# RG-LRU gate matmuls repacked as two 64-row halves, with a partition-swapped gate bias and a tunable delay in the RMS statistic

A Trainium2 kernel in Tile, reviewed for correctness before it was run.

## The reference

~~~python
import math
import jax, jax.numpy as jnp
from jax import lax
import numpy as np
D_MODEL = 1024
BATCH = 1
SEQ = 1024
DEPTH = 1
DEC_BATCH = 8
DEC_SEQ = 8
PAST_LEN = 8192
PAGE_SIZE = 128
PLE_DIM = 256
D_LRU = D_MODEL
LRU_BLOCKS = 16
LRU_BLOCK = D_LRU // LRU_BLOCKS
LRU_CONV = 4
LRU_C = 8.0
RET_HEADS = 8
RET_DK = 64
RET_DV = 128
RET_CHUNK = 128
ROPE_BASE = 10000.0
D_FF = 3 * D_MODEL
FFN_CONV = 3
EPS = 1e-6
IN_SPLITS = (D_LRU, D_LRU, RET_HEADS * RET_DK, RET_HEADS * RET_DK,
             RET_HEADS * RET_DV, RET_HEADS * RET_DV, D_MODEL, D_MODEL)
D_IN = 2 * D_LRU + 2 * RET_HEADS * RET_DK + 2 * RET_HEADS * RET_DV + 2 * D_MODEL
kernel_name = 'hybrid_rglru_retention_convffn_step'
def _rmsnorm(x, g):
    xf = x.astype(jnp.float32)
    y = xf * lax.rsqrt(jnp.mean(xf * xf, axis=-1, keepdims=True) + EPS)
    return (y * g.astype(jnp.float32)).astype(x.dtype)
def _causal_dwconv(x, buf, w, b):
    width = w.shape[0]
    L = x.shape[1]
    xc = jnp.concatenate([buf.astype(x.dtype), x], axis=1)
    y = sum((xc[:, j:j + L] * w[j] for j in range(width)), b.astype(x.dtype))
    return y, xc[:, xc.shape[1] - (width - 1):]
def _rglru(x, h0, w_r, b_r, w_i, b_i, lam):
    B, L, C = x.shape
    xb = x.reshape(B, L, LRU_BLOCKS, LRU_BLOCK)
    r = jax.nn.sigmoid((jnp.einsum('blgi,gij->blgj', xb, w_r).reshape(B, L, C) + b_r).astype(jnp.float32))
    ig = jax.nn.sigmoid((jnp.einsum('blgi,gij->blgj', xb, w_i).reshape(B, L, C) + b_i).astype(jnp.float32))
    log_a = -LRU_C * r * jax.nn.softplus(-lam.astype(jnp.float32))
    a = jnp.exp(log_a)
    u = jnp.sqrt(-jnp.expm1(2.0 * log_a)) * (ig * x.astype(jnp.float32))
    def combine(lhs, rhs):
        a1, b1 = lhs
        a2, b2 = rhs
        return a1 * a2, a2 * b1 + b2
    a_cum, b_cum = lax.associative_scan(combine, (a, u), axis=1)
    h = a_cum * h0.astype(jnp.float32)[:, None] + b_cum
    return h.astype(x.dtype), h[:, -1].astype(h0.dtype)
def _rotary(x, pos):
    half = x.shape[-1] // 2
    inv = ROPE_BASE ** (-jnp.arange(half, dtype=jnp.float32) / half)
    ang = pos.astype(jnp.float32)[:, None] * inv[None, :]
    cos = jnp.cos(ang)[None, :, None, :]
    sin = jnp.sin(ang)[None, :, None, :]
    xf = x.astype(jnp.float32)
    x1, x2 = xf[..., :half], xf[..., half:]
    return jnp.concatenate([x1 * cos - x2 * sin, x2 * cos + x1 * sin], axis=-1)
def _retention(q, k, v, s0):
    B, L, H, DK = q.shape
    DV = v.shape[-1]
    C = math.gcd(L, RET_CHUNK)
    n = L // C
    log_gamma = jnp.log1p(-(2.0 ** (-5.0 - jnp.arange(H, dtype=jnp.float32))))
    idx = jnp.arange(C)
    rel = idx[:, None] - idx[None, :]
    decay_mask = jnp.where(rel[None] >= 0,
                           jnp.exp(log_gamma[:, None, None] * jnp.maximum(rel, 0).astype(jnp.float32)[None]),
                           0.0)
    q_decay = jnp.exp(log_gamma[None, :] * (idx + 1).astype(jnp.float32)[:, None])[None, :, :, None]
    k_decay = jnp.exp(log_gamma[None, :] * (C - 1 - idx).astype(jnp.float32)[:, None])[None, :, :, None]
    chunk_decay = jnp.exp(log_gamma * C)[None, :, None, None]
    def to_chunks(t):
        return jnp.swapaxes(t.astype(jnp.float32).reshape(B, n, C, H, t.shape[-1]), 0, 1)
    def step(s, blk):
        qc, kc, vc = blk
        scores = jnp.einsum('bihd,bjhd->bhij', qc, kc) * decay_mask[None]
        o = jnp.einsum('bhij,bjhe->bihe', scores, vc)
        o = o + jnp.einsum('bihd,bhde->bihe', qc, s) * q_decay
        s_new = s * chunk_decay + jnp.einsum('bjhd,bjhe->bhde', kc * k_decay, vc)
        return s_new, o
    s_fin, o = lax.scan(step, s0.astype(jnp.float32), (to_chunks(q), to_chunks(k), to_chunks(v)))
    o = jnp.swapaxes(o, 0, 1).reshape(B, L, H, DV)
    return o, s_fin.astype(s0.dtype)
def _head_norm(o, g, b):
    B, L, H, DV = o.shape
    mu = jnp.mean(o, axis=-1, keepdims=True)
    var = jnp.mean(jnp.square(o - mu), axis=-1, keepdims=True)
    y = ((o - mu) * lax.rsqrt(var + EPS)).reshape(B, L, H * DV)
    return y * g.astype(jnp.float32) + b.astype(jnp.float32)
def _split_cols(proj):
    parts = []
    off = 0
    for size in IN_SPLITS:
        parts.append(proj[..., off:off + size])
        off += size
    return parts
def _layer(x, p, pos, conv_lru0, h_lru0, s_ret0, conv_ffn0,
           g_mix, w_in, w_lru_conv, b_lru_conv, w_r, b_r, w_i, b_i, lru_lambda, w_lru_out,
           gn_g, gn_b, w_ret_out, w_o, g_ffn, w_up, w_ffn_conv, b_ffn_conv, w_down,
           w_ple, g_ple, w_ple_gate):
    B, L, _ = x.shape
    nx = _rmsnorm(x, g_mix)
    proj = nx @ w_in
    lx, lg, q, k, v, rg, ga, gb = _split_cols(proj)
    xc, conv_lru_new = _causal_dwconv(lx, conv_lru0, w_lru_conv, b_lru_conv)
    hs, h_lru_new = _rglru(xc, h_lru0, w_r, b_r, w_i, b_i, lru_lambda)
    ya = (hs * jax.nn.gelu(lg)) @ w_lru_out
    qh = _rotary(q.reshape(B, L, RET_HEADS, RET_DK), pos)
    kh = _rotary(k.reshape(B, L, RET_HEADS, RET_DK), pos) * (RET_DK ** -0.5)
    o, s_ret_new = _retention(qh, kh, v.reshape(B, L, RET_HEADS, RET_DV), s_ret0)
    o = _head_norm(o, gn_g, gn_b).astype(x.dtype)
    yb = (o * jax.nn.silu(rg)) @ w_ret_out
    merged = jax.nn.sigmoid(ga) * ya + jax.nn.sigmoid(gb) * yb
    x = x + merged @ w_o
    up = _rmsnorm(x, g_ffn) @ w_up
    upc, conv_ffn_new = _causal_dwconv(up, conv_ffn0, w_ffn_conv, b_ffn_conv)
    gate, val = upc[..., :D_FF], upc[..., D_FF:]
    x = x + (jax.nn.gelu(gate) * val) @ w_down
    e = _rmsnorm(p.astype(x.dtype) @ w_ple, g_ple)
    x = x + jax.nn.sigmoid(x @ w_ple_gate) * e
    return x, conv_lru_new, h_lru_new, s_ret_new, conv_ffn_new
def _run_group(x, p, pos, st_conv_lru, st_h, st_ret, st_conv_ffn, weights, g_final):
    cl, hl, rl, cf = [], [], [], []
    for i in range(DEPTH):
        lw = tuple(w[i] for w in weights)
        x, c1, h1, r1, f1 = _layer(x, p[i], pos, st_conv_lru[i], st_h[i], st_ret[i], st_conv_ffn[i], *lw)
        cl.append(c1)
        hl.append(h1)
        rl.append(r1)
        cf.append(f1)
    y = _rmsnorm(x, g_final)
    return y, jnp.stack(cl), jnp.stack(hl), jnp.stack(rl), jnp.stack(cf)
def setup_inputs(seed: int = 0) -> dict:
    key = jax.random.key(seed)
    ks = jax.random.split(key, 32)
    f32 = jnp.float32
    def nrm(k, shape, scale):
        return jax.random.normal(k, shape, f32) * scale
    H_DV = RET_HEADS * RET_DV
    u = jax.random.uniform(ks[16], (DEPTH, D_LRU), f32, 0.9, 0.999)
    a_base = u ** (1.0 / LRU_C)
    lru_lambda = jnp.log(a_base) - jnp.log1p(-a_base)
    return {
        'x_prompt': nrm(ks[0], (BATCH, SEQ, D_MODEL), 1.0),
        'x_sample': nrm(ks[1], (DEC_BATCH, DEC_SEQ, D_MODEL), 1.0),
        'p_prompt': nrm(ks[2], (DEPTH, BATCH, SEQ, PLE_DIM), 1.0),
        'p_sample': nrm(ks[3], (DEPTH, DEC_BATCH, DEC_SEQ, PLE_DIM), 1.0),
        'state_lru_conv': nrm(ks[4], (DEPTH, DEC_BATCH, LRU_CONV - 1, D_LRU), 1.0),
        'state_lru_h': nrm(ks[5], (DEPTH, DEC_BATCH, D_LRU), 0.5),
        'state_ret': nrm(ks[6], (DEPTH, DEC_BATCH, RET_HEADS, RET_DK, RET_DV), 0.5),
        'state_ffn_conv': nrm(ks[7], (DEPTH, DEC_BATCH, FFN_CONV - 1, 2 * D_FF), 1.0),
        'g_mix': 1.0 + nrm(ks[8], (DEPTH, D_MODEL), 0.05),
        'w_in': nrm(ks[9], (DEPTH, D_MODEL, D_IN), D_MODEL ** -0.5),
        'w_lru_conv': nrm(ks[10], (DEPTH, LRU_CONV, D_LRU), LRU_CONV ** -0.5),
        'b_lru_conv': nrm(ks[11], (DEPTH, D_LRU), 0.02),
        'w_r': nrm(ks[12], (DEPTH, LRU_BLOCKS, LRU_BLOCK, LRU_BLOCK), LRU_BLOCK ** -0.5),
        'b_r': nrm(ks[13], (DEPTH, D_LRU), 0.02),
        'w_i': nrm(ks[14], (DEPTH, LRU_BLOCKS, LRU_BLOCK, LRU_BLOCK), LRU_BLOCK ** -0.5),
        'b_i': nrm(ks[15], (DEPTH, D_LRU), 0.02),
        'lru_lambda': lru_lambda,
        'w_lru_out': nrm(ks[17], (DEPTH, D_LRU, D_MODEL), D_LRU ** -0.5),
        'gn_g': 1.0 + nrm(ks[18], (DEPTH, H_DV), 0.05),
        'gn_b': nrm(ks[19], (DEPTH, H_DV), 0.02),
        'w_ret_out': nrm(ks[20], (DEPTH, H_DV, D_MODEL), H_DV ** -0.5),
        'w_o': nrm(ks[21], (DEPTH, D_MODEL, D_MODEL), D_MODEL ** -0.5),
        'g_ffn': 1.0 + nrm(ks[22], (DEPTH, D_MODEL), 0.05),
        'w_up': nrm(ks[23], (DEPTH, D_MODEL, 2 * D_FF), D_MODEL ** -0.5),
        'w_ffn_conv': nrm(ks[24], (DEPTH, FFN_CONV, 2 * D_FF), FFN_CONV ** -0.5),
        'b_ffn_conv': nrm(ks[25], (DEPTH, 2 * D_FF), 0.02),
        'w_down': nrm(ks[26], (DEPTH, D_FF, D_MODEL), D_FF ** -0.5),
        'w_ple': nrm(ks[27], (DEPTH, PLE_DIM, D_MODEL), PLE_DIM ** -0.5),
        'g_ple': 1.0 + nrm(ks[28], (DEPTH, D_MODEL), 0.05),
        'w_ple_gate': nrm(ks[29], (DEPTH, D_MODEL, D_MODEL), D_MODEL ** -0.5),
        'g_final': 1.0 + nrm(ks[30], (D_MODEL,), 0.05),
    }
def reference(x_prompt, x_sample, p_prompt, p_sample, state_lru_conv, state_lru_h, state_ret, state_ffn_conv,
              g_mix, w_in, w_lru_conv, b_lru_conv, w_r, b_r, w_i, b_i, lru_lambda, w_lru_out,
              gn_g, gn_b, w_ret_out, w_o, g_ffn, w_up, w_ffn_conv, b_ffn_conv, w_down,
              w_ple, g_ple, w_ple_gate, g_final):
    weights = (g_mix, w_in, w_lru_conv, b_lru_conv, w_r, b_r, w_i, b_i, lru_lambda, w_lru_out,
               gn_g, gn_b, w_ret_out, w_o, g_ffn, w_up, w_ffn_conv, b_ffn_conv, w_down,
               w_ple, g_ple, w_ple_gate)
    bp, lp = x_prompt.shape[0], x_prompt.shape[1]
    ls = x_sample.shape[1]
    z_conv_lru = jnp.zeros((DEPTH, bp, LRU_CONV - 1, D_LRU), x_prompt.dtype)
    z_h = jnp.zeros((DEPTH, bp, D_LRU), x_prompt.dtype)
    z_ret = jnp.zeros((DEPTH, bp, RET_HEADS, RET_DK, RET_DV), x_prompt.dtype)
    z_conv_ffn = jnp.zeros((DEPTH, bp, FFN_CONV - 1, 2 * D_FF), x_prompt.dtype)
    pos_prompt = jnp.arange(lp, dtype=jnp.int32)
    y_prompt, cl_p, h_p, r_p, cf_p = _run_group(x_prompt, p_prompt, pos_prompt, z_conv_lru, z_h, z_ret,
                                                z_conv_ffn, weights, g_final)
    pos_sample = PAST_LEN + jnp.arange(ls, dtype=jnp.int32)
    y_sample, cl_s, h_s, r_s, cf_s = _run_group(x_sample, p_sample, pos_sample, state_lru_conv, state_lru_h,
                                                state_ret, state_ffn_conv, weights, g_final)
    return (y_prompt, y_sample, cl_p, h_p, r_p, cf_p, cl_s, h_s, r_s, cf_s)
_drawn_inputs = setup_inputs
def setup_inputs(seed=0):
    import zlib
    import numpy as np
    out = dict(_drawn_inputs(seed))
    spreads = {}
    factors = {'b_r': 8.0, 'b_i': 7.974, 'gn_g': 3.629, 'gn_b': 8.0, 'b_ffn_conv': 3.96, 'g_ple': 2.71}
    for name, (base, spread) in spreads.items():
        noise = np.random.default_rng([zlib.crc32(name.encode()), seed]).standard_normal(out[name].shape)
        drawn = base * np.exp(spread * noise) if base else spread * noise
        out[name] = __import__('jax').numpy.asarray(drawn.astype(out[name].dtype))
    for name, factor in factors.items():
        out[name] = (out[name] * factor).astype(out[name].dtype)
    return out
~~~

## The kernel before

This version passed the check below.

Parts that the change does not touch are left out, as marked.

~~~python
from collections import deque
from contextlib import ExitStack
import numpy as np
import concourse.bass as bass
import concourse.tile as tile
from concourse import mybir
F32 = mybir.dt.float32
F32R = mybir.dt.float32r
AF = mybir.ActivationFunctionType
ALU = mybir.AluOpType
EPS = 1e-6
SEQ, NSEQ, LSEQ = 1024, 8, 8
HALF = SEQ // 2
PAST = 8192
HEADS = 8
FF = 24
GRP = 4
RING = 3
RAW = 3
WIDE = 16
NROW = 68
LEAD_A, LEAD_B = 2, 4
# ... lines 23 to 28 left out
VEC, NVEC = columns((
# ... lines 30 to 32 left out
CST, NCST = columns((
# ... lines 34 to 43 left out
PRODUCTS = {
# ... lines 45 to 47 left out
SUMS = ("s1", "s2", "s3", "s4")
CHUNK = 4
PLAIN = 4
def ffn_plan():
    plan, steps, down = [("ple", 0), ("ple", 1)], 0, 0
    plan += [("up", s * FF + f) for f in range(PLAIN) for s in range(2)]
    for f in range(PLAIN, FF):
        todo = [(f, 1), (f, 6)] + [(f - 1, 3)] * (f > PLAIN) + [(f, p) for p in (7, 5, 4, 2)]
        ready = min(f - 4, down + 2)
        for i, x in enumerate(todo):
            plan.append(("step", *x))
            steps += 1
# ... lines 60 to 65 left out
PLAN, DOWNS = ffn_plan()
# ... lines 67 to 88 left out
ORDER = slot_order(0) + slot_order(1)
NU = len(ORDER)
PACKED = [(n, i) for n, c in (("lx", 8), ("q", 4), ("k", 4), ("v", 8), ("lg", 8), ("ga", 8), ("ya", 8), ("rg", 8), ("gb", 8), ("yb", 8), ("wo", 8)) for i in range(c)]
PACKED += [("up", s * FF + f) for f in range(FF) for s in range(2)]
PACKED += [(n, i) for n, c in (("down", FF), ("ple", 2), ("gate", 8)) for i in range(c)]
WHERE = {w: i for i, w in enumerate(PACKED)}
def log_gamma():
    return np.log1p(-(2.0 ** (-5.0 - np.arange(HEADS))))
class Half:
    def __init__(self, hf):
# ... lines 99 to 101 left out
        self.n = self.T // self.G
        self.chunks = [(c * 128, 128) for c in range(4)] + ([(512, 64)] if hf else [])
        self.groups = [slice(g * self.n, (g + 1) * self.n) for g in range(self.G)]
class Job:
    def __init__(self, owner, gen, delay, rate):
        self.owner, self.gen, self.rate, self.wait = owner, gen, rate, delay
        self.done, self.val = False, None
    def step(self):
        try:
            self.wait += next(self.gen) or 1
        except StopIteration as e:
            self.done, self.val = True, e.value
    def tick(self):
        self.wait -= self.rate
        while not self.done and self.wait <= 0:
            self.step()
    def get(self):
        while not self.done:
            self.step()
        return self.val
def value(x):
    return x.get() if isinstance(x, Job) else x
class Trunk:
    def __init__(self, ctx, tc, io):
        self.tc, self.nc, self.io = tc, tc.nc, io
        const = ctx.enter_context(tc.tile_pool(name="const", bufs=1))
        rowp = ctx.enter_context(tc.tile_pool(name="rows", bufs=1))
        psp = ctx.enter_context(tc.tile_pool(name="ps", bufs=1, space=bass.MemoryType.PSUM))
        def ct(shape, name, dt=F32):
            return const.tile(shape, dt, name=name)
        self.vec = ct([128, NVEC], "vec")
        self.cst = ct([128, NCST], "cst")
        self.ones = ct([128, 128], "ones", F32R)
        self.warm = ct([128, 128], "warm")
        self.spn = ct([128, 8], "spn")
        self.spp = ct([128, 8], "spp")
        self.stl = ct([128, 8, 27], "stl")
        self.sth = ct([128, 8, 9], "sth")
        self.stf = ct([128, 48, 18], "stf")
        self.sS = ct([128, 8, 128], "sS")
        self.small = [ct([128, 8], f"small{i}") for i in range(6)]
        self.rstd = ct([128, 2, 5], "rstd")
        self.msq = ct([128, 5], "msq")
        self.bst = ct([128, 8, 6], "bst")
        self.bag = ct([128, 8, 2], "bag")
        self.hst = ct([128, 8], "hst")
        self.hrs = ct([128, 8], "hrs")
        self.hnb = ct([128, 8], "hnb")
        self.raw = [ct([128, 8, 128], f"raw{i}") for i in range(RAW)]
        self.whi = [ct([128, 8, 128], f"whi{i}", F32R) for i in range(RING)]
        self.wlo = [ct([128, 8, 128], f"wlo{i}", F32R) for i in range(RING)]
        self.rowp = rowp
        self.banks = deque(psp.tile([128, 512], F32, name=f"bank{i}") for i in range(8))
        self.free = deque(range(WIDE, NROW))
        self.wide = deque(range(WIDE))
        self.held = {}
        self.jobs = []
        self.cur = 0
        self.half = None
        dram = ctx.enter_context(tc.tile_pool(name="sums", bufs=1, space=bass.MemoryType.DRAM))
        self.sums = [dram.tile([128, CHUNK, len(SUMS), 512], F32, name=f"sums{i}") for i in range(FF // CHUNK)]
        self.embed = [dram.tile([128, 8, 576], F32, name=f"embed{i}") for i in range(2)]
        self.phase = ""
        self.low, self.forced = {}, {}
    def new(self, n=None, dt=F32, wide=False):
# ... lines 167 to 174 left out
        t = self.rowp.tile([128, 604 if i < WIDE else 576], dt, tag=f"row{i}", name=f"row{i}")
# ... lines 176 to 185 left out
    def ps_new(self, n):
# ... lines 187 to 190 left out
        return [self.banks.popleft() for _ in range(n)]
    def ps_rel(self, ps):
        self.banks.extend(ps)
    def v(self, name, m):
        c = VEC[name] + m
        return self.vec[:, c:c + 1]
    def c(self, name, w, off=0, p=128):
        c = CST[name] + off
# ... lines 199 to 214 left out
    def load(self, i):
# ... lines 216 to 218 left out
        if ORDER[i][0] != "halves":
            self.nc.sync.dma_start(raw, self.io["wpk"][WHERE[ORDER[i]]])
            return
        for h, (f, p) in enumerate(ORDER[i][1:]):
            self.nc.sync.dma_start(raw[:, 4 * h:4 * h + 4].rearrange("p a b -> p (a b)"), self.half_unit(f, PRODUCTS[p][0]))
    def half_unit(self, f, name):
        if name in SUMS:
            return self.sums[f // CHUNK][:, f % CHUNK, SUMS.index(name), :]
        u, h = int(name[1]) - 1, int(name[2]) - 1
        return self.io["wpk"][WHERE[("up", u * FF + f)], :, 512 * h:512 * h + 512]
    def make_sums(self):
        nc = self.nc
# ... lines 231 to 256 left out
    def split_lo(self, i):
        if i < NU:
            j = i % RING
            self.nc.vector.tensor_sub(self.wlo[j], self.raw[i % RAW], self.whi[j].bitcast(F32))
    def block(self, groups, ps, wh, wl, xp, start, stop):
        xh, xl = xp
        for w, x, s, e in ((wh, xh, start, False), (wh, xl, False, False), (wl, xh, False, stop)):
            for b, g in zip(ps, groups):
                self.nc.tensor.matmul(b[:, 0:g.stop - g.start], lhsT=w, rhs=x[:, g], start=s, stop=e)
    def begin(self, what):
# ... lines 267 to 269 left out
        return i
    def unit(self, H, what, specs, after=None, groups=None):
        i = self.begin(what)
        for b, (ps, xp, start, stop) in enumerate(specs):
            xp = self.need(xp)
            self.block(groups or H.groups, ps, self.whi[i % RING][:, b], self.wlo[i % RING][:, b], xp, start, stop)
            if after and b in after:
                after[b]()
            self.tick()
            self.hook(i, b)
    def first_units(self, H, xn, w):
        i = [self.begin(("lx", m)) for m in range(2)]
        ps = [self.ps_new(H.G) for _ in range(2)]
        for k in range(8):
            for m in range(2):
                wh, wl = (x[i[m], k // 4][:, 128 * (k % 4):128 * (k % 4) + 128] for x in w)
                self.block(H.groups, ps[m], wh, wl, xn[k], k == 0, k == 7)
                self.tick()
            if k == 0:
# ... lines 289 to 296 left out
        return ps
    def gates_abreast(self, x2p, groups):
        i = [self.begin(("gate", m)) for m in range(2)]
        ps = [self.ps_new(len(groups)) for _ in range(2)]
        for m, k in [(m, k) for m in range(2) for k in range(7)] + [(0, 7), (1, 7)]:
            j = i[m] % RING
            self.block(groups, ps[m], self.whi[j][:, k], self.wlo[j][:, k], self.need(x2p[k]), k == 0, k == 7)
            self.tick()
            if m == 0:
# ... lines 306 to 310 left out
    def dense(self, H, what, xps):
        ps = self.ps_new(H.G)
        self.unit(H, what, [(ps, xps[k], k == 0, k == 7) for k in range(8)])
        return ps
    def pair(self, H, row, keep=False):
        nc = self.nc
        hi, lo = self.new(2, F32R)
# ... lines 318 to 332 left out
    def mul_ps(self, H, out, ps, row):
        for b, g in zip(ps, H.groups):
            self.nc.vector.tensor_mul(out[:, g], b[:, 0:H.n], row[:, g])
        self.ps_rel(ps)
    def add_ps(self, H, row, ps):
        for b, g in zip(ps, H.groups):
            self.nc.vector.tensor_add(row[:, g], b[:, 0:H.n], row[:, g])
        self.ps_rel(ps)
    def act_ps(self, H, out, ps, func, **kw):
        for b, g in zip(ps, H.groups):
            self.nc.scalar.activation(out[:, g], b[:, 0:H.n], func, **kw)
        self.ps_rel(ps)
    def square(self, x, ssum, m, eng=None):
        nc = self.nc
        if m == 0:
            nc.scalar.activation(ssum, x, AF.Square)
            return
        s = self.new()
        n = x.shape[1]
        nc.scalar.activation(s[:, 0:n], x, AF.Square)
        if eng and m == 7:
            return s
        yield 1
        (eng or nc.gpsimd).tensor_add(ssum, ssum, s[:, 0:n])
        self.rel(s)
    def stat(self, chunks, ssum, slot, after=None):
        nc = self.nc
        n = len(chunks)
        full = sum(nt == 128 for _, nt in chunks)
        ps = self.ps_new(1)[0]
        for c, (t0, nt) in enumerate(chunks):
            for i, x in enumerate(ssum):
                nc.tensor.matmul(
                    ps[0:nt, c:c + 1], lhsT=x[:, t0:t0 + nt], rhs=self.c("mean", 1),
                    start=i == 0, stop=i == len(ssum) - 1,
                )
        self.rel(ssum)
        nc.vector.tensor_scalar_add(self.msq[:, 0:full], ps[:, 0:full], EPS)
        if full < n:
            nc.vector.tensor_scalar_add(self.msq[0:64, full:n], ps[0:64, full:n], EPS)
        self.ps_rel([ps])
        rs = self.rstd[:, slot, 0:n]
        nc.gpsimd.tensor_tensor(rs, self.msq[:, 0:n], self.c("mhalf", 1).to_broadcast([128, n]), op=ALU.pow)
        if after:
            after()
        yield 3
        hi, lo = self.new(2, F32R)
        nc.vector.tensor_mul(
            hi[:, 0:128 * full].rearrange("p (c t) -> p c t", c=full),
            self.c("ident", 128).unsqueeze(1).to_broadcast([128, full, 128]),
            rs[:, 0:full].unsqueeze(2).to_broadcast([128, full, 128]),
        )
        if full < n:
            nc.vector.tensor_mul(
                hi[0:64, 128 * full:128 * full + 64], self.c("ident", 64, p=64), rs[0:64, full:n].to_broadcast([64, 64])
            )
        for c, (t0, nt) in enumerate(chunks):
            nc.vector.scalar_tensor_tensor(
                lo[0:nt, t0:t0 + nt], self.c("ident", nt, p=nt), rs[0:nt, c:c + 1], hi[0:nt, t0:t0 + nt].bitcast(F32),
                op0=ALU.mult, op1=ALU.subtract,
            )
        yield 4
        rb = self.new()
        for t0, nt, k in ((0, 128 * full, 128), (128 * full, 64, 64))[:1 + (full < n)]:
            ps = self.ps_new(1)[0]
            for i, d in enumerate((hi, lo)):
                nc.tensor.matmul(ps[:, 0:nt], lhsT=self.ones[0:k, :], rhs=d[0:k, t0:t0 + nt], start=i == 0, stop=i == 1)
            nc.scalar.copy(rb[:, t0:t0 + nt], ps[:, 0:nt])
            self.ps_rel([ps])
        self.rel(hi, lo)
        return rb
    def bt(self, ap):
        return ap.rearrange("p (b t) -> p b t", b=NSEQ)
    def seqs(self, xf, w):
        return self.bt(xf[:, 512 + w:512 + w + NSEQ * (8 + w)])
    def evac_flat(self, H, ps, xf, rb, w):
        nc = self.nc
        if not H.hf:
            nc.vector.tensor_mul(xf[:, w:w + 512], ps[0][:, 0:512], rb[:, 0:512])
        else:
            nc.vector.tensor_mul(xf[:, w:w + 288], ps[0][:, 0:288], rb[:, 0:288])
            nc.vector.tensor_mul(xf[:, w + 288:w + 512], ps[1][:, 0:224], rb[:, 288:512])
            nc.vector.tensor_mul(
                self.seqs(xf, w)[:, :, w:w + 8], self.bt(ps[1][:, 224:288]), self.bt(rb[:, 512:576])
            )
        self.ps_rel(ps)
    def prefix(self, H, xf, st, w):
        nc = self.nc
# ... lines 421 to 428 left out
    def conv(self, H, xf, w, wcol, bcol, out=None):
        nc = self.nc
        n = 512 + (NSEQ * (8 + w) if H.hf else 0)
        t = self.new(wide=True)
        nc.scalar.activation(t[:, 0:n], xf[:, 0:n], AF.Identity, bias=bcol, scale=wcol(0))
        yield 2
        for j in range(1, w + 1):
            if j < w or out is None:
                nc.vector.scalar_tensor_tensor(t[:, 0:n], xf[:, j:j + n], wcol(j), t[:, 0:n], op0=ALU.mult, op1=ALU.add)
            else:
                for o, a, b in zip(self.compact(H, out), self.split_flat(H, xf, w, j), self.split_flat(H, t, w, 0)):
                    nc.vector.scalar_tensor_tensor(o, a, wcol(j), b, op0=ALU.mult, op1=ALU.add)
        self.rel(xf)
# ... lines 442 to 448 left out
    def softplus(self):
        nc = self.nc
        lam = self.vec[:, VEC["lam"]:VEC["lam"] + 8]
        n, z, s, q, p, t = self.small
        G = nc.gpsimd
# ... lines 454 to 471 left out
    def x_in(self, H):
        return self.io["xA"] if H.hf == 0 else self.io["xB"]
    def p0_stat(self, H):
        nc = self.nc
        T = H.T
        ssum = self.new()
        xs = []
        def fetch():
            xs.append(self.new())
            nc.sync.dma_start(xs[-1][:, 0:T], self.x_in(H)[:, len(xs) - 1, :])
        for _ in range(3):
            fetch()
            yield 5
        yield 6
        for k in range(8):
            yield from self.square(xs[k][:, 0:T], ssum[:, 0:T], k)
            self.rel(xs[k])
            if k < 5:
                fetch()
            yield 7
        yield 4
        return (yield from self.stat(H.chunks, [ssum], H.hf))
    def p0(self, H, xn):
        nc = self.nc
        T = H.T
        xs = []
        def fetch():
            xs.append(self.new())
            nc.sync.dma_start(xs[-1][:, 0:T], self.x_in(H)[:, len(xs) - 1, :])
        fetch()
        fetch()
        yield 6
        for k in range(8):
            if k < 6:
                fetch()
            xn.append((yield from self.pair_scaled(H, xs[k], self.v("g_mix", k))))
            self.rel(xs[k])
            yield 4
    def gate_weights(self, wait):
        nc = self.nc
        w, his, los = self.new(4), [], []
        for j in range(2):
            for s in range(2):
                nc.sync.dma_start(w[2 * j + s][:, 0:512], self.io["wri"][j, :, s * 512:(s + 1) * 512])
        yield wait
        for x in w:
            hi, lo = self.new(2, F32R)
            nc.scalar.copy(hi[:, 0:512], x[:, 0:512])
            yield 1
            nc.vector.tensor_sub(lo[:, 0:512], x[:, 0:512], hi[:, 0:512].bitcast(F32))
            self.rel(x)
            his.append(hi)
            los.append(lo)
            yield 1
        return his, los
    def j_lx(self, H, m, ps, xf, rb, wri, rs, gis):
        nc = self.nc
        T = H.T
        self.evac_flat(H, ps, xf, self.need(rb), 3)
        yield 1
        self.suffix(H, xf, self.stl[:, m], 3)
        xc = self.new()
        yield from self.conv(H, xf, 3, lambda j: self.v("cw", 8 * j + m), self.v("cb", m), out=xc)
        yield 3
        xp = yield from self.pair(H, xc, keep=True)
        yield 4 if H.hf else 9
        his, los = self.need(wri)
        c0 = (m % 4) * 128
        pg = [self.ps_new(H.G) for _ in range(2)]
        for j in range(2):
            s = 2 * j + m // 4
            self.block(H.groups, pg[j], his[s][:, c0:c0 + 128], los[s][:, c0:c0 + 128], xp, True, True)
        self.rel(xp)
        yield 1
        r, gi = self.new(2)
        self.act_ps(H, r, pg[0], AF.Sigmoid, bias=self.v("b_r", m))
        self.act_ps(H, gi, pg[1], AF.Sigmoid, bias=self.v("b_i", m))
        yield 2
        nc.gpsimd.tensor_mul(gi[:, 0:T], gi[:, 0:T], xc[:, 0:T])
        self.rel(xc)
        rs[m], gis[m] = r, gi
    def lru(self, H, rs, gis, hs, wri, lx):
        nc = self.nc
        T = H.T
        for j in lx:
            self.need(j)
        self.rel(wri)
        a = [None] * 8
        def square(m):
            t = self.new()
            nc.scalar.activation(t[:, 0:T], a[m][:, 0:T], AF.Square)
            return t
        def rest(m, t):
            nc.vector.scalar_tensor_tensor(rs[m][:, 0:T], t[:, 0:T], 1.0, rs[m][:, 0:T], op0=ALU.add, op1=ALU.mult)
            self.rel(t)
        t = None
        for m in range(8):
            a[m] = self.new()
            nc.scalar.activation(a[m][:, 0:T], rs[m][:, 0:T], AF.Exp, scale=self.spn[:, m:m + 1])
            yield 1
            if t is not None:
# ... lines 573 to 605 left out
    def tables(self, H, i, rb):
        nc = self.nc
        src = self.io["tabA"] if H.hf == 0 else self.io["tabB"]
        t = self.new(2)
        for j in range(2):
            nc.sync.dma_start(t[j][:, 0:H.T], src[i, j])
        yield 6
        rb = self.need(rb)
# ... lines 614 to 617 left out
    def rotary(self, H, ps, tab, dst):
        nc = self.nc
        T = H.T
        cs, sn = self.need(tab)
        t = self.new(4)
        for b, x, y in ((0, cs, 0), (1, sn, 1), (0, sn, 2), (1, cs, 3)):
            for k, g in zip(ps[b], H.groups):
                nc.vector.tensor_mul(t[y][:, g], k[:, 0:H.n], x[:, g])
        self.ps_rel(ps[0])
        self.ps_rel(ps[1])
        self.rel(tab)
        yield 2
        for p in range(2):
            s = slice(64 * p, 64 * p + 64)
            eng = nc.vector if p else nc.gpsimd
            eng.tensor_sub(dst[p][0:64, 0:T], t[0][s, 0:T], t[1][s, 0:T])
# ... lines 634 to 694 left out
    def retention(self, H, q, k, vt, ogn):
# ... lines 696 to 701 left out
        for c in range(4):
# ... lines 703 to 751 left out
            for s in range(2):
# ... lines 753 to 756 left out
                S = self.sS[:, 4 * s:4 * s + 4].rearrange("p h e -> p (h e)")
# ... lines 758 to 905 left out
    def j_lg(self, H, ps, rb, h):
        nc = self.nc
        T = H.T
# ... lines 909 to 917 left out
    def j_silu(self, H, ps, rb):
        nc = self.nc
        T = H.T
# ... lines 921 to 928 left out
    def j_gated(self, H, ogn, srg, h):
# ... lines 930 to 934 left out
        return (yield from self.pair(H, ogn))
    def j_wo(self, H, ps, x, m, sq):
        self.add_ps(H, x, ps)
        yield 1
# ... lines 939 to 946 left out
    def operands(self, H, x1, x1p, X, held):
        nc = self.nc
        V = nc.vector
# ... lines 950 to 988 left out
    def step(self, H, X, prep, rb, P, f, p):
# ... lines 990 to 1022 left out
        V = nc.vector
# ... lines 1024 to 1076 left out
    def j_first(self, H, rb, xg, bank):
        n = H.T // 2
        r = yield from self.late(rb)
        self.nc.vector.tensor_mul(xg[:, 2:2 + n], bank[:, 0:n], r[:, 0:n])
        self.ps_rel([bank])
    def j_value(self, H, rb, v, xv, u):
        r = yield from self.late(rb)
        for o, a, b in zip(self.split_flat(H, xv, 2, 2), self.compact(H, v), self.compact(H, r)):
            self.nc.gpsimd.tensor_mul(o, a, b)
        self.rel(v)
# ... lines 1087 to 1100 left out
    def j_val(self, H, val, gate):
        t, n = self.need(val)
        g = self.need(gate)
        h = self.new()
        for o, a, b in zip(self.compact(H, h), self.split_flat(H, g, 2, 0), self.split_flat(H, t, 2, 0)):
            self.nc.vector.tensor_mul(o, a, b)
        self.rel(g, t)
        yield 2
        return (yield from self.pair(H, h))
    def j_down(self, H, ps, x, last):
# ... lines 1111 to 1113 left out
        yield 1
        return (yield from self.pair(H, x, keep=True))
    def down(self, H, d, P, x1):
        g, j = divmod(d, GRP)
# ... lines 1118 to 1120 left out
        for mi in range(2):
            ps = self.ps_new(H.G)
            for kk in range(GRP):
                b = GRP * mi + kk
                self.block(
                    H.groups, ps, self.whi[i % RING][:, b], self.wlo[i % RING][:, b], self.need(P[GRP * g + kk]["hp"]), kk == 0, kk == GRP - 1
                )
                self.tick()
# ... lines 1129 to 1131 left out
            for kk in range(GRP):
                self.rel(P.pop(GRP * g + kk)["hp"])
        return out if last else []
    def ple(self, H, j, pp, esum):
        i = self.begin(("ple", j))
        for mi in range(4):
            ps = self.ps_new(H.G)
            for kk in range(2):
                b = 2 * mi + kk
                self.block(H.groups, ps, self.whi[i % RING][:, b], self.wlo[i % RING][:, b], self.need(pp[kk]), kk == 0, kk == 1)
                self.tick()
                self.hook(i, b)
            self.start(self.j_ple(H, ps, 4 * j + mi, esum))
        if j:
            self.rel(pp)
    def j_ple(self, H, ps, m, esum):
        e = self.new()
        self.act_ps(H, e, ps, AF.Copy)
        self.nc.scalar.dma_start(self.embed[H.hf][:, m, 0:H.T], e[:, 0:H.T])
        yield 1
        yield from self.square(e[:, 0:H.T], esum[:, 0:H.T], m)
        self.rel(e)
    def stat_later(self, H, esum):
        yield 1
        return (yield from self.stat(H.chunks, [esum], H.hf))
    def j_embed(self, H, pe, rb):
        r = self.need(rb)
        for m in range(8):
            self.nc.vector.scalar_tensor_tensor(
                pe[m][:, 0:H.T], pe[m][:, 0:H.T], self.v("g_ple", m), r[:, 0:H.T], op0=ALU.mult, op1=ALU.mult
            )
            yield 3
        self.rel(rb)
    def j_out(self, ps, g, x, pe, ssum, m, eng):
        nc = self.nc
        n = g.stop - g.start
        s = self.new()
        for b, o in zip(ps, range(0, n, 288)):
            w = min(288, n - o) if len(ps) > 1 else n
            nc.scalar.activation(s[:, o:o + w], b[:, 0:w], AF.Sigmoid)
        self.ps_rel(ps)
        yield 1
        nc.vector.tensor_mul(s[:, 0:n], s[:, 0:n], pe[:, g])
        nc.vector.tensor_add(x[:, g], x[:, g], s[:, 0:n])
        self.rel(s)
        yield 1
        return (yield from self.square(x[:, g], ssum[:, 0:n], m, eng))
    def j_final(self, H, g, x3, outs, ssum, slot, last):
        nc = self.nc
        n = g.stop - g.start
        def after():
            for m in range(8):
                nc.scalar.activation(x3[m][:, g], x3[m][:, g], AF.Identity, scale=self.v("g_final", m))
        yield 2
        sums = [ssum] + [s for s in [self.need(j) for j in outs] if s is not None]
        if not last:
            yield 14 if H.hf else 5
        chunks = [(t, min(128, n - t)) for t in range(0, n, 128)]
        rb = yield from self.stat(chunks, sums, slot, after if last else None)
        if not last:
            yield 2
        dst = self.io["yA"] if H.hf == 0 else self.io["yB"]
        for m in range(8):
            x = x3[m][:, g]
            if not last:
                nc.vector.scalar_tensor_tensor(x, x, self.v("g_final", m), rb[:, 0:n], op0=ALU.mult, op1=ALU.mult)
            else:
                (nc.gpsimd if m % 3 == 2 else nc.vector).tensor_mul(x, x, rb[:, 0:n])
            eng = nc.scalar if last and m % 2 else nc.sync
            eng.dma_start(dst[:, m, g], x)
            if not last:
                yield 3
        self.rel(rb)
    def run(self, H, res, nxt):
        nc = self.nc
        T = H.T
# ... lines 1208 to 1210 left out
        self.phase = f"{H.hf} lx"
        wri = res["wri"]
        rs, gis, hs = [None] * 8, [None] * 8, [None] * 8
        lx, tabs = [], []
        late = 0 if H.hf else 24
        first = None if H.hf else self.first_units(H, xn, res["w"])
        for m in range(8):
            xf = self.new(wide=True)
            self.prefix(H, xf, self.stl[:, m], 3)
            if m >= 6:
                tabs.append(self.start(self.tables(H, m - 6, rb)))
            ps = first[m] if first and m < 2 else self.dense(H, ("lx", m), xn)
            lx.append(self.start(self.j_lx(H, m, ps, xf, rb, wri, rs, gis), delay=max(0, late - 3 * m)))
        rb = self.need(rb)
        self.phase = f"{H.hf} qk"
        qk, rot = [], []
        lru = None
        for i in range(4):
            ps = []
            for j in range(2):
                ps.append(self.dense(H, ("q" if i < 2 else "k", 2 * (i % 2) + j), xn))
                if i == 1 and j == 1 - H.hf:
                    lru = self.start(self.lru(H, rs, gis, hs, wri, lx), delay=1, rate=0.6)
            if i < 2:
                tabs.append(self.start(self.tables(H, i + 2, rb)))
# ... lines 1236 to 1239 left out
        self.phase = f"{H.hf} v"
        vt = [self.new(2) for _ in H.chunks]
        for g in range(4):
            banks = self.ps_new(len(H.chunks))
            for j in range(2):
                i = self.begin(("v", 2 * g + j))
                wh, wl = (w[i % RING].rearrange("p a b -> p (a b)") for w in (self.whi, self.wlo))
                for c, (t0, nt) in enumerate(H.chunks):
                    b = banks[c][0:nt, 0:256]
                    for kk in range(4):
                        xh, xl = (x[:, t0:t0 + nt] for x in xn[4 * j + kk])
                        ws = slice(kk * 256, kk * 256 + 256)
                        nc.tensor.matmul(b, lhsT=xh, rhs=wh[:, ws], start=j == 0 and kk == 0, stop=False)
                        nc.tensor.matmul(b, lhsT=xh, rhs=wl[:, ws], start=False, stop=False)
                        nc.tensor.matmul(b, lhsT=xl, rhs=wh[:, ws], start=False, stop=j == 1 and kk == 3)
                        if kk % 2:
                            self.tick()
# ... lines 1257 to 1261 left out
                    if j:
# ... lines 1263 to 1265 left out
                        )
                        self.ps_rel([banks[c]])
        self.phase = f"{H.hf} lg"
        rbn = self.start(self.p0_stat(nxt), delay=6) if nxt is not None else None
        self.need(lru)
        if nxt is None:
            nc.sync.dma_start(self.io["ostl"], self.stl)
            nc.sync.dma_start(self.io["osth"], self.sth)
        g1 = [self.start(self.j_lg(H, self.dense(H, ("lg", m), xn), rb, hs[m])) for m in range(8)]
        self.phase = f"{H.hf} ya"
# ... lines 1276 to 1296 left out
        def xload(m):
            xr[m] = self.new()
            nc.sync.dma_start(xr[m][:, 0:T], self.x_in(H)[:, m, :])
        for m in range(3):
            xload(m)
        srcp = self.io["pA"] if H.hf == 0 else self.io["pB"]
        def j_p(kk):
            p = self.new()
            nc.sync.dma_start(p[:, 0:T], srcp[:, kk, :])
            yield 10
            return (yield from self.pair(H, p))
        pp = [self.start(j_p(kk), delay=8 + kk) for kk in range(2)]
        sq = [self.new()]
        x1p = []
        for m in range(8):
            if m + 3 < 8:
                xload(m + 3)
            ps = self.dense(H, ("wo", m), mg)
            x1p.append(self.start(self.j_wo(H, ps, xr[m], m, sq)))
        x1 = [xr[m] for m in range(8)]
        self.rel(mg)
        def stat2():
            yield 8
            for j in x1p:
                self.need(j)
            return (yield from self.stat(H.chunks, sq, H.hf))
        rb = self.start(stat2())
        self.phase = f"{H.hf} ffn"
        n = T // 2
        X = {x: [] for _, x in PRODUCTS.values()}
        held = []
        prep = self.start(self.operands(H, x1, x1p, X, held), delay=10)
        P = {}
        esum = self.new()
        emb = None
        for what, *x in PLAN:
            if what == "step":
                if x == [PLAIN, 1]:
                    prep.get()
                    self.rel(x1p[:4])
                    for r in x1p[4:]:
                        for name, h in (("b21", slice(0, n)), ("b22", slice(n, T))):
                            X[name].append(tuple(y[:, h] for y in r.get()))
                self.step(H, X, prep, rb, P, *x)
            elif what == "up":
                self.up(H, *x, x1p, rb, P)
            elif what == "ple":
                self.ple(H, *x, pp, esum)
                if x == [1]:
                    emb = self.start(self.stat_later(H, esum), delay=10)
            else:
                self.down(H, *x, P, x1)
        self.rel(held, x1p[4:])
        pe = []
        for m in range(8):
            pe.append(self.new())
            nc.sync.dma_start(pe[m][:, 0:T], self.embed[H.hf][:, m, 0:T])
        emb = self.start(self.j_embed(H, pe, emb), delay=10)
        self.phase = f"{H.hf} down"
# ... lines 1356 to 1365 left out
        if nxt is not None:
            nres["wri"] = self.start(self.gate_weights(6), delay=24)
        else:
            nc.sync.dma_start(self.io["ostf"], self.stf)
        parts = [slice(0, T)] if nxt is not None else [slice(0, 320), slice(320, T)]
        fin = []
        for i, g in enumerate(parts):
            last = nxt is None and i == len(parts) - 1
            ssum = self.new()
            outs = []
            groups = H.groups if nxt is not None else [g]
            first = self.gates_abreast(x2p, groups) if i == 0 else []
            for m in range(8):
                if m < len(first):
                    ps = first[m]
                else:
                    ps = self.ps_new(len(groups))
                    self.unit(H, ("gate", m), [(ps, x2p[k], k == 0, k == 7) for k in range(8)], groups=groups)
                self.need(emb)
                outs.append(self.start(self.j_out(ps, g, x1[m], pe[m], ssum, m, nc.vector if last else None)))
            fin.append(self.start(self.j_final(H, g, x1, outs, ssum, i, last)))
        self.rel(x2p)
        def end():
# ... lines 1389 to 1396 left out
    def main(self):
        nc = self.nc
        io = self.io
        A, B = Half(0), Half(1)
        with self.tc.manual_schedule():
            nc.scalar.dma_start(self.vec[:, 0:8], io["vec"][:, 0:8])
            nc.vector.memset(self.warm, 1.0)
            nc.vector.tensor_copy(self.ones, self.warm)
            ps = self.ps_new(1)
            for _ in range(10):
                nc.tensor.matmul(ps[0][:, 0:128], lhsT=self.warm, rhs=self.warm, start=True, stop=True)
            self.ps_rel(ps)
            nc.vector.memset(self.msq, 1.0)
            T = A.T
            xs = []
            def x_load():
                x = self.new()
                nc.sync.dma_start(x[:, 0:T], self.x_in(A)[:, len(xs), :])
                xs.append(x)
            ws, whs, wls = {}, {}, {}
            res = {"xn": [], "w": (whs, wls)}
            def w_load(i, h):
                ws[i, h] = self.new()
                nc.sync.dma_start(ws[i, h][:, 0:512], io["wpk"][i, :, 512 * h:512 * h + 512])
            def w_hi(i, h):
                whs[i, h] = self.new(dt=F32R)
# ... lines 1423 to 1427 left out
            def x_split():
                k = len(res["xn"])
                g = self.pair_scaled(A, xs[k], self.v("g_mix", k))
                try:
                    while True:
                        next(g)
                except StopIteration as e:
# ... lines 1435 to 1440 left out
            w_load(0, 1)
            w_load(1, 1)
            for _ in range(5):
                x_load()
            self.load(2)
            self.load(3)
            nc.sync.dma_start(self.cst, io["cst"])
            nc.scalar.dma_start(self.vec[:, 8:NVEC], io["vec"][:, 8:NVEC])
            nc.sync.dma_start(self.stl, io["stl"])
            self.load(4)
            w_hi(0, 0)
            w_lo(nc.vector, 0, 0)
            x_split()
            w_hi(1, 0)
            w_lo(nc.gpsimd, 1, 0)
            x_split()
            x_split()
            w_hi(0, 1)
            w_lo(nc.vector, 0, 1)
            w_hi(1, 1)
            w_lo(nc.gpsimd, 1, 1)
            for _ in range(5):
                x_split()
            nc.sync.dma_start(self.sth, io["sth"])
            res["wri"] = self.start(self.gate_weights(14))
            def rstd():
                acc = []
                for k in range(8):
                    sq = self.new()
                    if k < 5:
                        nc.scalar.activation(sq[:, 0:T], xs[k][:, 0:T], AF.Square)
                    else:
                        nc.vector.tensor_mul(sq[:, 0:T], xs[k][:, 0:T], xs[k][:, 0:T])
                    self.rel(xs[k])
                    yield 0.5
                    if k in (0, 4):
                        acc.append(sq)
                        continue
                    eng = nc.gpsimd if k < 4 else nc.vector
                    eng.tensor_add(acc[-1][:, 0:T], acc[-1][:, 0:T], sq[:, 0:T])
                    self.rel(sq)
                nc.vector.tensor_add(acc[0][:, 0:T], acc[0][:, 0:T], acc[1][:, 0:T])
                self.rel(acc[1])
                yield 17
                return (yield from self.stat(A.chunks, [acc[0]], 0))
            res["rb"] = self.start(rstd(), delay=6)
            def softplus():
                yield 30
                self.softplus()
                nc.sync.dma_start(self.stf, io["stf"])
            self.start(softplus())
            self.start(self.make_sums())
# ... lines 1493 to 1497 left out
OUTS = {
# ... lines 1499 to 1501 left out
def units(w):
    K, M = w.shape
# ... lines 1504 to 1553 left out
def rotary_tables():
# ... lines 1555 to 1558 left out
    for hf in range(2):
        pos = np.arange(HALF) + HALF * hf
        e = np.arange(HALF) + 1.0
        if hf:
            pos = np.concatenate([pos, np.tile(PAST + np.arange(LSEQ), NSEQ)])
            e = np.concatenate([e, np.tile(np.arange(LSEQ) + 1.0, NSEQ)])
# ... lines 1565 to 1609 left out
def unpack(r):
# ... lines 1611 to 1619 left out
    S = r["oS"].reshape(2, 2, 32, 4, 2, 128)
# ... lines 1621 to 1623 left out
    return tuple(np.ascontiguousarray(o) for o in outs)
def body(tc, io):
    with ExitStack() as ctx:
        Trunk(ctx, tc, io).main()
def kernel(**inputs):
# ... lines 1629 to 1632 left out
    io = {n: nc.dram_tensor(n, x.shape, F32, kind="ExternalInput").ap() for n, x in arrays.items()}
    for n, s in OUTS.items():
        io[n] = nc.dram_tensor(n, s, F32, kind="ExternalOutput").ap()
# ... lines 1636 to 1640 left out
~~~

## The change

The gate weights for r and i are block diagonal in 64×64 blocks, so half of every 128×128 stationary operand was zeros. The change packs the r and i blocks of one channel chunk into a single dense 128×128 tile and multiplies each 64-row half separately. The two row tiles can share the array, and the weight rows and split work are halved. A copy of `b_i` with its partition halves exchanged serves the i outputs, which land on the opposite half. `stat` also gains a `slack` argument, so the statistics that are not urgent give the pow and the diagonal build more ticks.

~~~diff
--- before.py
+++ after.py
@@ -132,8 +132,9 @@
         self.vec = ct([128, NVEC], "vec")
         self.cst = ct([128, NCST], "cst")
         self.ones = ct([128, 128], "ones", F32R)
         self.warm = ct([128, 128], "warm")
+        self.b_sw = ct([128, 8], "b_sw")
         self.spn = ct([128, 8], "spn")
         self.spp = ct([128, 8], "spp")
         self.stl = ct([128, 8, 27], "stl")
         self.sth = ct([128, 8, 9], "sth")
@@ -354,9 +355,9 @@
             return s
         yield 1
         (eng or nc.gpsimd).tensor_add(ssum, ssum, s[:, 0:n])
         self.rel(s)
-    def stat(self, chunks, ssum, slot, after=None):
+    def stat(self, chunks, ssum, slot, after=None, slack=(3, 4)):
         nc = self.nc
         n = len(chunks)
         full = sum(nt == 128 for _, nt in chunks)
         ps = self.ps_new(1)[0]
@@ -374,9 +375,9 @@
         rs = self.rstd[:, slot, 0:n]
         nc.gpsimd.tensor_tensor(rs, self.msq[:, 0:n], self.c("mhalf", 1).to_broadcast([128, n]), op=ALU.pow)
         if after:
             after()
-        yield 3
+        yield slack[0]
         hi, lo = self.new(2, F32R)
         nc.vector.tensor_mul(
             hi[:, 0:128 * full].rearrange("p (c t) -> p c t", c=full),
             self.c("ident", 128).unsqueeze(1).to_broadcast([128, full, 128]),
@@ -390,9 +391,9 @@
             nc.vector.scalar_tensor_tensor(
                 lo[0:nt, t0:t0 + nt], self.c("ident", nt, p=nt), rs[0:nt, c:c + 1], hi[0:nt, t0:t0 + nt].bitcast(F32),
                 op0=ALU.mult, op1=ALU.subtract,
             )
-        yield 4
+        yield slack[1]
         rb = self.new()
         for t0, nt, k in ((0, 128 * full, 128), (128 * full, 64, 64))[:1 + (full < n)]:
             ps = self.ps_new(1)[0]
             for i, d in enumerate((hi, lo)):
@@ -508,12 +509,16 @@
             self.rel(xs[k])
             yield 4
     def gate_weights(self, wait):
         nc = self.nc
-        w, his, los = self.new(4), [], []
-        for j in range(2):
-            for s in range(2):
-                nc.sync.dma_start(w[2 * j + s][:, 0:512], self.io["wri"][j, :, s * 512:(s + 1) * 512])
+        w, his, los = self.new(2), [], []
+        for s in range(2):
+            for b in range(2):
+                for g in range(2):
+                    nc.sync.dma_start(
+                        w[s][64 * b:64 * b + 64, 0:512].rearrange("p (m x) -> p m x", m=4)[:, :, 64 * (g ^ b):64 * (g ^ b) + 64],
+                        self.io["wri"][g, 64 * b:64 * b + 64, 512 * s:512 * s + 512].rearrange("p (m x) -> p m x", m=4)[:, :, 64 * b:64 * b + 64],
+                    )
         yield wait
         for x in w:
             hi, lo = self.new(2, F32R)
             nc.scalar.copy(hi[:, 0:512], x[:, 0:512])
@@ -535,18 +540,27 @@
         yield 3
         xp = yield from self.pair(H, xc, keep=True)
         yield 4 if H.hf else 9
         his, los = self.need(wri)
-        c0 = (m % 4) * 128
+        cols = slice((m % 4) * 128, (m % 4) * 128 + 128)
+        wh, wl = his[m // 4], los[m // 4]
         pg = [self.ps_new(H.G) for _ in range(2)]
+        xh, xl = xp
+        for w, x, start, stop in ((wh, xh, True, False), (wh, xl, False, False), (wl, xh, False, True)):
+            for b, g in enumerate(H.groups):
+                for j in range(2):
+                    rows = slice(64 * j, 64 * j + 64)
+                    nc.tensor.matmul(pg[j][b][:, 0:H.n], lhsT=w[rows, cols], rhs=x[rows, g], start=start, stop=stop)
+        self.rel(xp)
+        yield 1
+        r, gi = self.new(2)
         for j in range(2):
-            s = 2 * j + m // 4
-            self.block(H.groups, pg[j], his[s][:, c0:c0 + 128], los[s][:, c0:c0 + 128], xp, True, True)
-        self.rel(xp)
-        yield 1
-        r, gi = self.new(2)
-        self.act_ps(H, r, pg[0], AF.Sigmoid, bias=self.v("b_r", m))
-        self.act_ps(H, gi, pg[1], AF.Sigmoid, bias=self.v("b_i", m))
+            rows = slice(64 * j, 64 * j + 64)
+            for b, g in zip(pg[j], H.groups):
+                own, other = rows, slice(64 - 64 * j, 128 - 64 * j)
+                nc.scalar.activation(r[rows, g], b[own, 0:H.n], AF.Sigmoid, bias=self.v("b_r", m)[own])
+                nc.scalar.activation(gi[rows, g], b[other, 0:H.n], AF.Sigmoid, bias=self.b_sw[other, m:m + 1])
+            self.ps_rel(pg[j])
         yield 2
         nc.gpsimd.tensor_mul(gi[:, 0:T], gi[:, 0:T], xc[:, 0:T])
         self.rel(xc)
         rs[m], gis[m] = r, gi
@@ -1152,9 +1166,9 @@
         yield from self.square(e[:, 0:H.T], esum[:, 0:H.T], m)
         self.rel(e)
     def stat_later(self, H, esum):
         yield 1
-        return (yield from self.stat(H.chunks, [esum], H.hf))
+        return (yield from self.stat(H.chunks, [esum], H.hf, slack=(6, 7)))
     def j_embed(self, H, pe, rb):
         r = self.need(rb)
         for m in range(8):
             self.nc.vector.scalar_tensor_tensor(
@@ -1318,9 +1332,9 @@
         def stat2():
             yield 8
             for j in x1p:
                 self.need(j)
-            return (yield from self.stat(H.chunks, sq, H.hf))
+            return (yield from self.stat(H.chunks, sq, H.hf, slack=(6, 7)))
         rb = self.start(stat2())
         self.phase = f"{H.hf} ffn"
         n = T // 2
         X = {x: [] for _, x in PRODUCTS.values()}
@@ -1461,8 +1475,11 @@
             w_lo(nc.gpsimd, 1, 1)
             for _ in range(5):
                 x_split()
             nc.sync.dma_start(self.sth, io["sth"])
+            c = VEC["b_i"]
+            for j in range(2):
+                nc.sync.dma_start(self.b_sw[64 - 64 * j:128 - 64 * j, :], io["vec"][64 * j:64 * j + 64, c:c + 8])
             res["wri"] = self.start(self.gate_weights(14))
             def rstd():
                 acc = []
                 for k in range(8):
~~~

## The check

The check is the build for the chip, then a run in the instruction-level simulator with its race detector on. The run must end, and the outputs must be finite and agree with the reference within bounds. The ways it can end:

A. it passes
B. a data race: two accesses to the same memory (SBUF, PSUM or DRAM) that nothing orders, a PSUM bank conflict among them
C. a semaphore race: a wait that different increments can meet, or an increment or clear that is not ordered with a wait and can change what the wait sees
D. deadlock or hang: instructions wait on each other for ever, whether the build finds the cycle, the simulator stops, or the run times out
E. NaN or inf turns up in an output or on the way
F. wrong values: finite, but they differ from the reference by more than the check allows
G. a read of memory that was never written or still holds another tile's data, or an access out of bounds
H. the build refuses the kernel: no space, an operand or instruction that the hardware rules do not allow, or a check of the builder such as low-precision accumulation
I. the chip stops the program with an error

## The review, before the run

**Packing.** `w[s]` rows 64b, column half `g ^ b`, receive gate g of block b.
- For b=0 the left half is r and the right half is i. For b=1 the left is i and the right is r.
- The eight DMAs cover 2 tiles × 2 row halves × 2 column halves × 4 chunks, so all 512 columns on 128 partitions are written before `nc.scalar.copy(hi[:, 0:512], x[:, 0:512])`.
- The source columns `64 * b` of each 128 block are the diagonal blocks. The old full 128-row product was correct only if the rest were zeros.
- Later dims step inside a partition; partitions come from dim 0 alone.

**Output placement.** With K=64 and M=128, `pg[0]` holds r of block 0 on 0..63 and i of block 0 on 64..127. `pg[1]` holds i of block 1 on 0..63 and r of block 1 on 64..127.
- For j=0, `r[0:64]` reads `b[0:64]` and `gi[0:64]` reads `b[64:128]`.
- For j=1, `r[64:128]` reads `b[64:128]` and `gi[64:128]` reads `b[0:64]`. Both are right.
- `b_sw[64:128]` is loaded from vec rows 0..63 and `b_sw[0:64]` from rows 64..127. `self.b_sw[other, m:m + 1]` is therefore the right channel bias, on the same partitions as the PSUM input.
- Both loads are issued in `main` before any `j_lx`.

**PSUM.** The Trainium skill's PSUM page forbids different row tiles in one bank at the same time. Here j selects both the row tile and the bank list, so one bank sees only one row tile per use.
- Each bank gets start in pass 1 and stop in pass 3. The interleaved groups are in different banks, so `first_mm` clears nothing foreign.
- Peak banks stay 2·G. `self.ps_rel(pg[j])` follows all four (or two) reads of that list.

**Operands.** `lhsT=w[rows, cols]` and `rhs=x[rows, g]` start on the same partition, 0 or 64, which is a legal row-tile position. Cross-partition output of 64 lanes already occurs on the vector engine in `rotary`.

**Coverage.** `r` and `gi` are written on both halves and in every group: 512 columns, or 2×288. The `gpsimd.tensor_mul` over `0:T` reads nothing stale.

**Rows.** `gate_weights` now takes 2 rows and returns 4, instead of 4 and 8. `his[m // 4]` matches length 2. `self.rel(xp)` still follows the last matmul, and `self.rel(wri)` waits on every lx job.

**Slack.** `stat2` and `stat_later` share `self.rstd[:, H.hf]`, so a longer first yield could let one overwrite the other.
- Assuming default delay 0 and rate 1, `stat2` does its pow near tick 8 and reads `rs` near tick 14. It finishes near tick 21.
- `stat_later` starts after 16 ple ticks with delay 10, so its pow comes near tick 27. The windows do not meet.
- The first up unit ends near tick 24, after `rb` is ready.
- `hi` and `lo` are held three ticks longer. No bank is held across a yield.

**Space.** `b_sw` adds 32 bytes per partition. The listed large tiles sum to about 205,000 of about 212,800 bytes before `vec`, `cst` and the small tiles. The fit cannot be proved from the lines shown, but 32 bytes is little.

**Numerics.** The nonzero products and the three-pass split are unchanged; only zero terms are dropped.

The place that deserves the least trust is the activation that reads PSUM at partition 64 and writes SBUF at partition 0 (and the reverse), with the row-64 float32r matmul beside it. The visible code has no earlier use of either form, so a builder rule could object. Row supply in the ffn phase under the longer slack comes next.

A 86%, B 2%, C 0.5%, D 1.5%, E 0.5%, F 3%, G 1%, H 5%, I 0.5%.

Forecast: A

## The result

The version passed the check. It also gave the right result on a Trainium2 chip.

## Which parts matter

Each of these was run through the same check:

- the change without its part at lines 394 to 515 (from `yield 4`) of the kernel before: gave wrong values ("output 0 (1, 1024, 1024): relative error 7.204e-02 (under 2e-2 is asked for); farthest at (0, 682, 2): -1.3007274866104126 for -1.8561726808547974 / output 1 (8, 8, 1024): relative error 1.912e-02 (under 2e-2 is asked for); farthest at (4, 6, 523): 2.7078404426574707 for 2.587522029876709 / output 2 (1, 1, 3, 1024): relative error 4.247e-07 (under 2e-2 is asked for); farthest at (0, 0, 1, 152): -2.0136497020721436 for -2.0136518478393555")
- the change without its part at lines 539 to 543 (from `c0 = (m % 4) * 128`) of the kernel before: was refused by the build ("IndexError: list index out of range /   line 203, in tick: j.tick() /   line 117, in tick: self.step()")
- the change without its part at lines 1322 to 1465 (from `return (yield from self.stat(H.chunks, sq, H.hf))`) of the kernel before: was refused by the build ("  line 1650, in kernel: with tile.TileContext(nc) as tc:")

## Why

The version passes because four coordinated edits agree on one layout: the packed weights, the row-half matmuls, the half-swapped reads and the half-swapped bias.

**Weights.** Column half `64 * (g ^ b)` on rows `64 * b` gets gate g of block b. Rows 0..63 therefore hold [r, i] and rows 64..127 hold [i, r]. The four DMAs per tile cover all 512 columns on 128 partitions before `nc.scalar.copy(hi[:, 0:512], x[:, 0:512])`, so nothing unwritten is read.

The run without the part at 394 to 515 shows how much rests on this. The old loader returns four tiles in the order (r, s0), (r, s1), (i, s0), (i, s1), while the new reader takes `his[m // 4]`, which is always an r tile. By the code, and with the zeros that the change describes, r stays right and the i product comes from the zero half, so `gi` becomes the sigmoid of the bias alone. The tool reports finite values with 7.204e-02 on output 0, while output 2, the conv state computed before the gates, stays at 4.247e-07. That fits. That part also carries `yield slack[1]`. Without it the second yield is again the 4 with which the version before passed, so the loader is the likelier cause, though no run separates the two.

**Indexing.** The run without the part at 539 to 543 keeps `s = 2 * j + m // 4` against a list of two. At m = 0, j = 1 gives s = 2, and the build stops with "IndexError: list index out of range".

**Banks.** `pg[j][b]` ties the row tile to the bank through the same j, so two row tiles never write one bank in the same use. Each bank starts its group in the first pass and stops it in the third, and no other open group shares it. Putting both j halves in one bank would have mixed row tiles there, and the second start would have cleared the first group's bits. That slip was not run.

**Reads.** For j = 0, `r[0:64]` takes `b[0:64]` and `gi[0:64]` takes `b[64:128]`. For j = 1, `r[64:128]` takes `b[64:128]` and `gi[64:128]` takes `b[0:64]`. `self.ps_rel(pg[j])` follows every read of that list.

**Bias.** `b_sw[64:128]` comes from vec rows 0..63 and `b_sw[0:64]` from rows 64..127. `self.b_sw[other, m:m + 1]` thus sits on the PSUM input's partitions and carries the output channel's value. The loads are emitted in `main` before `gate_weights` is started.

The run without the part at 1322 to 1465 drops these loads together with the slack of `stat2`. It is refused, and the printed frame is only "with tile.TileContext(nc) as tc:". A `b_sw` that is read and never written is the likely cause, but the message does not say so.

**Slack.** `stat2` and `stat_later` share a slot of `self.rstd`. The pass shows that the longer delays do not let one overwrite the other before it is read. The exact tick margins rest on left-out defaults of `start`.

**Not settled.** No run isolates the slack values or an unswapped bias. Losing the whole i product left output 1 at 1.912e-02, inside its bound, so a small bias slip could be weak in some outputs. The printed text stops at output 2 and does not show the LRU state. The speed gain was not shown.

## On a chip

The version gave the right result on a Trainium2 chip, so the 64-row tiles, the activations that change partition half and the separate banks are settled there for this input. What a simulator pass alone may leave open is whether two row tiles ever write one bank × quadrant together; the check names PSUM bank conflicts but does not say that it covers two writes of TensorE. The Trainium skill's PSUM page says that this raises an error or gives silently wrong sums on silicon, and the code avoids it by giving each j its own banks.

## The review in hindsight

The forecast was right. The step that decided it was following one j through the packing, the bank list and the two activations, summed up in "Here j selects both the row tile and the bank list, so one bank sees only one row tile per use." The check of `b_sw` by row range was equally sound. The runs bear out the coupling of loader and reader: taking out either side alone gave wrong values or an IndexError.

The place it trusted least, the activation from PSUM partition 64 to SBUF partition 0, was accepted by the build and came out right on the chip.

One soft spot is the slack argument. Its tick counts rest on "Assuming default delay 0 and rate 1", which the review states but could not check in the lines shown. The conclusion held, though not by a proof.

## What to carry to other kernels

When a block-diagonal weight is repacked, check loader, reader, output half and bias as one layout: above, removing the loader gave wrong values and removing the reader's indexing broke the build. When a matmul is split into row tiles, check that no two row tiles that can run together write one PSUM bank (here one index chooses both the row tile and the bank list), since the Trainium skill's PSUM page rules out two row tiles in one bank at once. Do not rely on every output to reveal a lost term: the run with the old loader exceeded the bound on output 0 but stayed inside it on output 1.
